# A change to a kernel

A Trainium2 kernel in Tile. Each change is traced through the code before it is run; then its result is given, and at the end why.

## The inputs

From the reference program:

~~~python
D_MODEL = 1024
BATCH = 1
SEQ = 512
DEPTH = 2
A_HEADS = 4
A_HEAD_DIM = 256
A_WIDTH = A_HEADS * A_HEAD_DIM
A_CHUNK = 64
CONV_WIDTH = 4
B_GROUPS = 4
B_GROUP_DIM = 256
B_WIDTH = B_GROUPS * B_GROUP_DIM
POOL_WINDOWS = (2, 4, 8, 16)
C_HEADS = 16
C_HEAD_DIM = 64
C_WIDTH = C_HEADS * C_HEAD_DIM
KV_RANK = 256
IDX_HEADS = 4
IDX_DIM = 64
TOP_K_MAX = 256
Q_BLOCK = 128
NUM_BUCKETS = 32
MAX_DISTANCE = 128
EPS = 1e-6
N_EVEN = (DEPTH + 1) // 2
N_ODD = DEPTH // 2
EVEN_SPLITS = (A_WIDTH, A_WIDTH, A_WIDTH, A_WIDTH, A_WIDTH, 2 * A_HEADS, B_WIDTH, B_WIDTH)
EVEN_IN = sum(EVEN_SPLITS)
ODD_SPLITS = (C_WIDTH, KV_RANK, IDX_HEADS * IDX_DIM, IDX_DIM, IDX_HEADS, C_WIDTH)
ODD_IN = sum(ODD_SPLITS)
N_MIXERS = 2
N_HEADS = 16
HEAD_DIM = 64
ATTN_WIDTH = N_HEADS * HEAD_DIM
A_KV_HEADS = 2
A_WINDOW = 128
B_KV_HEADS = 2
CMP_BLOCK = 32
CMP_STRIDE = 16
CMP_HIDDEN = 256
SEL_BLOCK = 64
SEL_TOPK = 16
SEL_LOCAL = 2
B_WINDOW = 512
REL_BUCKETS = 32
REL_MAX_DIST = 1024
def setup_inputs(seed=0):
    out = dict(first_inputs(seed))
    for name, value in second_inputs(seed + 1).items():
        if name != "x":
            out[name + "_2"] = value
    return out
def setup_inputs(seed=0):
    import zlib
    import numpy as np
    out = dict(_drawn_inputs(seed))
    spreads = {}
    factors = {'e_g_head': 5.278,
     'e_s_pool': 6.232,
     'o_norm': 4.941,
     'o_g_kv': 8.0,
     'o_g_q': 8.0,
     'o_g_k': 8.0,
     'attn_norm_2': 6.037,
     'a_b_qkv_2': 24.584,
     'a_sinks_2': 64.0,
     'a_b_o_2': 22.432,
     'b_cmp_pos_2': 200.0,
     'rel_table_2': 4.307,
     'ffn_norm_2': 8.0,
     'ffn_w_gu_2': 3.24,
     'ffn_w_down_2': 3.22,
     'b_w_in_2': 8.0,
     'b_cmp_w1_2': 8.0,
     'b_cmp_w2_2': 8.0,
     'b_w_o_2': 8.0}
    for name, (base, spread) in spreads.items():
        noise = np.random.default_rng([zlib.crc32(name.encode()), seed]).standard_normal(out[name].shape)
        drawn = base * np.exp(spread * noise) if base else spread * noise
        out[name] = jnp.asarray(drawn.astype(out[name].dtype))
    for name, factor in factors.items():
        out[name] = (out[name] * factor).astype(out[name].dtype)
    return out
~~~

## The kernel

This version passes the check below. Parts that the changes do not touch are left out, as marked.

~~~python
from contextlib import ExitStack
from itertools import chain
import numpy as np
import concourse.bass as bass
import concourse.tile as tile
from concourse import mybir
from concourse._compat import with_exitstack
F32 = mybir.dt.float32
F32R = mybir.dt.float32r
BF16 = mybir.dt.bfloat16
AF = mybir.ActivationFunctionType
ALU = mybir.AluOpType
AX = mybir.AxisListType.X
P = 128
# ... lines 15 to 21 left out
def f32(ap):
    return ap.bitcast(F32)
@with_exitstack
def kernel_body(ctx: ExitStack, tc: tile.TileContext, a: dict, out: bass.AP, upto: int = 9, start: int = 1):
# ... lines 26 to 30 left out
    wg = ctx.enter_context(tc.tile_pool(name="wg", bufs=1))
# ... lines 32 to 34 left out
    nar = ctx.enter_context(tc.tile_pool(name="nar", bufs=4))
# ... lines 36 to 44 left out
    def V(name, i=0, n=1, rows=slice(None)):
        o = VEC[name][0] + i
        return vec[rows, o:o + n]
    def C(name, i=0, n=None, rows=slice(None)):
        o, w = CST[name]
        return cst[rows, o + i:o + (w if n is None else i + n)]
# ... lines 51 to 63 left out
    banks = ctx.enter_context(tc.tile_pool(name="banks", bufs=1, space=bass.MemoryType.PSUM))
# ... lines 65 to 68 left out
        return banks.tile([P, T], F32, tag=f"b{i}", name=name)
    def set_banks(**roles):
# ... lines 71 to 73 left out
        psum["dense"] = psum["mm"]
    def use_mm(*roles):
        psum["mm"] = psum["dense"] + [i for r in roles for i in psum[r]]
    def ps_mm(name):
        return bank(min(psum["mm"], key=used.index), name)
    def ps_at(name, role="at"):
# ... lines 80 to 91 left out
        raw, = wtile("raw", 1024, F32, ("raw",))
# ... lines 93 to 111 left out
        pe.matmul(ps, wh, xh, start=first, stop=False)
        pe.matmul(ps, wh, xl, start=False, stop=False)
        pe.matmul(ps, wl, xh, start=False, stop=last)
    def dense(src, xh, xl, name="mm", M=P, w=None, mid=None, among=()):
# ... lines 116 to 129 left out
        with tc.issue_after(mid().ins) if mid else ExitStack():
# ... lines 131 to 181 left out
    def open_layer(name, raw, hl, tmps, roles, tw=T, weng=None):
        wpool["l"] = weng or [dve]
        es = ExitStack()
        set_banks(**roles)
        if raw or hl:
            wpool["ext"] = es.enter_context(tc.tile_pool(name=name + "w", bufs=1))
        wpool["raw"], wpool["hl"], wpool["nraw"], wpool["nhl"] = raw, hl, -1, -1
        lp = es.enter_context(tc.tile_pool(name=name, bufs=1))
        tp = es.enter_context(tc.tile_pool(name=name + "t", bufs=tmps))
        def tmp(nm, w=T):
            return tp.tile([P, tw], F32, tag="t", name=nm)[:, :w]
        return es, lp, tmp
# ... lines 194 to 209 left out
    def norm_split(n, k, gname, goff=0):
# ... lines 211 to 214 left out
        dve.scalar_tensor_tensor(l, X[k], g, f32(h), op0=ALU.mult, op1=ALU.subtract)
# ... lines 216 to 224 left out
    def rsqrt_cols(ps, scale, eps, n):
        v = nar.tile([P, 16], F32, tag="rv", name="rv")
        dve.tensor_scalar(v[:, :n], ps, scale, eps, op0=ALU.mult, op1=ALU.add)
# ... lines 228 to 243 left out
    def norm_bcast(n):
        pb, last = bcast_cols(lambda b: n.rtm[:, b:b + 1].to_broadcast([P, P]), "nrb")
# ... lines 246 to 256 left out
    def even():
        es, lp, tmp = open_layer("l1", 1, 3, 13, dict(mm=4, at=4), T + 16)
# ... lines 259 to 273 left out
        def proj(m, M=P, name="pj", mid=None, among=()):
            return dense(a["w_even"][m - 1], n.xh, n.xl, name, M, mid=mid, among=among)
        hg = lp.tile([P, 8], F32, name="hg")
        dve.tensor_scalar(hg, V("e_g_head", 0, 8), 0.5, None, op0=ALU.mult)
        hs = lp.tile([P, 8], F32, name="hs")
        dve.tensor_scalar(hs, V("e_s_pool", 0, 8), 0.5, None, op0=ALU.mult)
# ... lines 280 to 287 left out
        use_mm("at")
        gi, gf, ls, gF, gg, gM = (tmp("g4")[0:4] for j in range(6))
        ones4 = C("ones", 0, 1, rows=slice(0, 4)).to_broadcast([4, T])
        sc = dram.tile([4, T], F32, name="mscr")
        gcol = lp.tile([P, 32], F32, name="gcol")
        def gates(gt):
            for g, bias, o in ((gi, "b_i", 0), (gf, "b_f", 4)):
# ... lines 295 to 297 left out
                dve.tensor_scalar(g, ps[:4], V(bias, rows=slice(0, 4)), None, op0=ALU.add)
# ... lines 299 to 302 left out
            dve.tensor_tensor_scan(gF, ones4, ls, 0.0, op0=ALU.mult, op1=ALU.add)
            dve.tensor_sub(gg, gi, gF)
            dve.tensor_tensor_scan(gM, ones4, gg, 0.0, op0=ALU.mult, op1=ALU.max)
# ... lines 306 to 314 left out
        def conv_silu(ps, m, h, l):
# ... lines 316 to 320 left out
            for j in range(1, 4):
                dve.scalar_tensor_tensor(c, pre[:, 1 + j:1 + j + T], V("conv", j * 16 + m), c,
                                         op0=ALU.mult, op1=ALU.add)
            th = tmp("th")
            act.activation(th, c, AF.Tanh, scale=0.5)
            dve.scalar_tensor_tensor(th, th, 1.0, c, op0=ALU.add, op1=ALU.mult)
            split(h, l, th)
        def silu2(ps):
# ... lines 329 to 333 left out
            dve.scalar_tensor_tensor(s, th, 1.0, z, op0=ALU.add, op1=ALU.mult)
# ... lines 335 to 346 left out
        def v_tile_gates():
# ... lines 348 to 364 left out
            for b in range(NB):
                r = n.rtm[:, b:b + 1]
                dve.tensor_scalar(gt[:, b], pv[b][:, 256:], r, None, op0=ALU.mult)
# ... lines 368 to 390 left out
        def scores(h, r):
# ... lines 392 to 395 left out
            W = []
            for b in range(NB):
# ... lines 398 to 407 left out
                dve.scalar_tensor_tensor(wf, ps, 1.0 / 64, D, op0=ALU.mult, op1=ALU.mult)
                wh = lp.tile([P, w], F32R, tag=f"wh{b}", name="wh")
# ... lines 410 to 417 left out
        def values(h, r, W, so):
            vh, vl = r["v"]
            A = []
            ss = tmp("ss")
            for i in range(2):
                ps = ps_at("num")
                for b in range(NB):
                    vs = slice(i * P, (i + 1) * P)
                    mm3(ps[:, b * P:], vh[:, b, vs], vl[:, b, vs], *W[b], b == 0, b == NB - 1)
                av = tmp("av")
                dve.scalar_tensor_tensor(av, so[i], 1.0, ps, op0=ALU.add, op1=ALU.mult)
                A.append(av)
                if i == 0:
                    act.activation(ss, av, AF.Square)
                else:
                    s2 = tmp("cv")
                    act.activation(s2, av, AF.Square)
                    dve.tensor_add(ss, ss, s2)
            pq = ps_at("nq")
            among = []
            for x, of in enumerate((r["sum"], ss)):
                for b in range(NB):
                    among.append(lambda b=b, x=x, of=of: pe.matmul(
                        pq[:, 8 * x + 2 * b:8 * x + 2 * b + 2], of[:, b * P:(b + 1) * P], ones2, start=True, stop=True))
            pool_in(h, 0, [lambda: None] * 4 + among)
            nq = nar.tile([P, 16], F32, tag="nq", name="nq", bufs=2)
            dve.tensor_copy(nq, pq[:, :16])
            d = nar.tile([P, 4], F32, tag="den", name="den")
            dve.scalar_tensor_tensor(d, nq[:, 0:8:2], -1.0, nq[:, 0:8:2], op0=ALU.mult, op1=ALU.max)
            dve.tensor_max(d, d, gcol[:, 16 + h:32:4])
            dve.tensor_mul(d, d, d)
            dve.tensor_scalar(d, d, 4 * EPS, None, op0=ALU.mult)
            v = nar.tile([P, 4], F32, tag="hv", name="hv")
            dve.scalar_tensor_tensor(v, nq[:, 8:16:2], 1.0 / 256, d, op0=ALU.mult, op1=ALU.add)
            R = nar.tile([P, 4], F32, tag="hr", name="hr")
            pool.tensor_tensor(R, v, mhalf[:, :4], op=ALU.pow)
            pb = bcast_cols(lambda b: R[:, b:b + 1].to_broadcast([P, P]), "hrb")[0]
            RBh = tmp("RBh")
            act.copy(RBh, pb)
            return A, RBh
# ... lines 458 to 461 left out
        def finish_a(h, A, RBh, sz):
            for i in range(2):
                m = 2 * h + i
                dve.scalar_tensor_tensor(A[i], A[i], hg[:, m:m + 1], RBh, op0=ALU.mult, op1=ALU.mult)
# ... lines 466 to 470 left out
        def pool_in(g, i, among=()):
# ... lines 472 to 486 left out
            dve.scalar_tensor_tensor(q, cur[:, 16:], 1.0 / win, u[:, 16:], op0=ALU.mult, op1=ALU.subtract)
# ... lines 488 to 495 left out
        def pool_out(g, i):
# ... lines 497 to 504 left out
            dve.scalar_tensor_tensor(t, ps, hs[:, m:m + 1], s, op0=ALU.mult, op1=ALU.mult)
# ... lines 506 to 538 left out
        for h in range(4):
            more = h < 3
            W = scores(h, R[h])
# ... lines 542 to 547 left out
            A, RBh = values(h, R[h], W, so)
# ... lines 549 to 567 left out
            wo += wout(h)
        run_steps(wo, [a["w_odd"][m] for m in (4, 2)])
        es.close()
        return nx
    rsc = []
    ahead = const.tile([16, P], F32, name="ahead")
    pool.memset(ahead, -NEG)
    tab = const.tile([32, 2, 16], F32, name="tab")
    nc.scalar.dma_start(tab, a["tables"])
    def bias_rows(tmp, after=None):
        with tc.issue_after(after.ins) if after is not None else ExitStack():
            write_bias(tmp)
    def write_bias(tmp):
        for i in range(2):
            oh = tmp("oh")[:32]
            nc.scalar.dma_start(oh, a["onehot"][:, i])
            ps = ps_at("rb")
            pe.matmul(ps[:16], tab[:, i], oh, start=True, stop=True)
            rv = tmp("rv")[:16]
            act.activation(rv, ps[:16], AF.Identity, scale=-1.0)
            sc = dram.tile([P, 16, 640], F32, name=f"rsc{i}")
            sv = sc.rearrange("p h z -> h p z")
            nc.scalar.dma_start(sv[:, :, :T], rv[:, None, :].to_broadcast([16, P, T]))
            nc.scalar.dma_start(sv[:, :, T:], ahead[:, None, :].to_broadcast([16, P, P]))
            rsc.append(sc)
    def strip_ap(i, h, nh, x0, w):
        s = rsc[i]
        return bass.AP(tensor=s.tensor, offset=s.offset + 127 + x0 + h * 640,
                       ap=[[16 * 640 - 1, P], [640, nh], [1, w]])
    def attend(half, lp, qk, strip, probs, mask=None, gate=None, lbufs=2):
        i0 = 2 * half
        W0, nb = (i0 + 1) * P, i0 + 2
        W = 2 * W0 + P
        LL = lp.tile([P, W], F32, tag=f"L{half}", name="L", bufs=lbufs)
        sm = nar.tile([P, 8], F32, tag="sm", name="sm", bufs=8)
        Ls, lgs = [], []
        for ii in range(2):
            i, S = i0 + ii, W0 + ii * P
            if ii == 0 or half:
                bank = ps_at("lg", "lg")
            lg = bank[:, 0:S] if half or not ii else bank[:, P:P + S]
            masked = mask is not None and mask[i] is not None
            qk(lg, i, S, not masked)
            if masked:
                pe.matmul(lg, identb, mask[i], start=False, stop=True)
            lgs.append(lg)
        for ii, lg in enumerate(lgs):
            L = LL[:, ii * W0:ii * W0 + lg.shape[1]]
            dve.tensor_tensor_reduce(L, lg, strip[:, (1 - ii) * P:], 1.0, -NEG, op0=ALU.add, op1=ALU.min,
                                     accum_out=sm[:, ii:ii + 1])
            act.activation(L, L, AF.Exp, scale=-1.0, bias=sm[:, ii:ii + 1], accum_out=sm[:, 2 + ii:3 + ii])
# ... lines 619 to 625 stand in the diff
                (dve if ii == half else pool).tensor_scalar(Ls[ii], Ls[ii], sm[:, 4 + ii:5 + ii], gate(i0 + ii),
                                                            op0=ALU.mult, op1=ALU.mult)
        yield
        ph, pl = probs()
        order = [(b, ii) for b in range(nb) for ii in range(2) if ii or b < nb - 1]
        for o in range(0, len(order), 4):
            pt = ps_at("pt")
            blocks = order[o:o + 4]
            for x, (b, ii) in enumerate(blocks):
                pe.transpose(pt[:, x * P:(x + 1) * P], Ls[ii][:, b * P:(b + 1) * P], ident)
            w = len(blocks) * P
            d = slice(o * P, o * P + w)
            act.copy(ph[:, d], pt[:, :w])
            dve.tensor_sub(pl[:, d], pt[:, :w], f32(ph[:, d]))
        yield
    def prob_tiles(lp, half, heads, bufs):
        W = 3 * P if half == 0 else 7 * P
        return [lp.tile([P, heads, W], F32R, tag=f"p{x}{half}", name="p" + x, bufs=bufs) for x in "hl"]
    def attend_values(dst, half, vv, probs, start, stop):
        nb = 2 * half + 2
        for b in range(nb):
            w = P if b == nb - 1 else 256
            for x, p in enumerate(probs):
                pe.matmul(dst[:, :, 256 - w:], vv(b), p[:, :, 256 * b:256 * b + w], start=start and x + b == 0,
                          stop=stop and x == 1 and b == nb - 1)
    def qk2r(qd, k, half):
        def f(lg, i, S, stop):
            o = (i - 2 * half) * P
            pe.matmul(lg, qd[:, 0, o:o + P], k[:, :S], start=True, stop=False)
            pe.matmul(lg, qd[:, 1, o:o + P], k[:, :S], start=False, stop=stop)
        return f
    def qk2(q, k):
        def f(lg, i, S, stop):
            bs = slice(i * P, (i + 1) * P)
            pe.matmul(lg, q[:, bs], k[0][:, :S], start=True, stop=False)
            pe.matmul(lg, q[:, bs], k[1][:, :S], start=False, stop=stop)
        return f
    def stack_heads(qs, t, eng):
        for r in range(2):
            hi, lo = slice(64 * r, 64 * r + 64), slice(64 - 64 * r, 128 - 64 * r)
            act.copy(qs[r][hi], t[hi])
            eng.tensor_sub(qs[r][lo], t[hi], f32(qs[r][hi]))
    def gather_pair(p, o, half, tmp):
        t = tmp("ol")
        act.copy(t[0:64], p[64:128])
        for r in range(2):
# ... lines 672 to 678 stand in the diff
                    lp.tile([P, T], F32R, tag="rl", name=name + "l", bufs=9))
        def evac(ps):
            t = tmp("ev")
            dve.tensor_mul(t, ps, n.RB)
            return t
        def proj(m, done):
            def run(w):
                ps = ps_mm("pj")
                for k, _ in enumerate(parts(ps, w, n.xh, n.xl)):
                    if k < KD - 1:
                        yield
                done(ps)
                yield
            return (lambda: wload(a["w_odd"][m], 1024)), run
        gqk = lp.tile([P, 1], F32, name="gqk")
        dve.scalar_tensor_tensor(gqk, V("o_g_q"), -0.125, V("o_g_k"), op0=ALU.mult, op1=ALU.mult)
        zero = C("zero").to_broadcast([P, T])
        Z = {}
        def index_keys(pk):
            ki = Z["ki"] = rt("ki")
            kf = tmp("kf")
            dve.tensor_mul(kf[0:64], pk[0:64], n.RB[0:64])
            dve.tensor_mul(kf[64:128], pk[0:64], n.RB[0:64])
            split(ki[0], ki[1], kf)
            wt = Z["wt"] = tmp("wt")
            dve.tensor_mul(wt[0:4], pk[64:68], n.RB[64:68])
        wi = lp.tile([P, 16], F32, name="wi")
        def index_weights():
            pw = ps_at("wi")
            for b in range(NB):
                pe.transpose(pw[:, 4 * b:4 * b + 4], Z["wt"][0:4, b * P:(b + 1) * P], ident[:4, :4])
            dve.tensor_scalar(wi, pw[:, :16], 1.0 / 16, None, op0=ALU.mult)
        qi = []
        def index_query(ps):
            t = evac(ps)
            r = rt("qi")
            stack_heads(r, t, (dve, dve)[len(qi) // 2])
            qi.extend(r)
        def score_tiles():
            l0 = lp.tile([P, 384], F32, tag="L0", name="s0", bufs=2)
            l1 = lp.tile([P, 896], F32, tag="L1", name="s1", bufs=2)
            return {1: l0[:, :256], 2: l1[:, 512:], 3: l1[:, :512]}
        bufA, bufB = score_tiles(), score_tiles()
        def score(i, h):
            S = (i + 1) * P
            sc = bufA[i]
            ps = ps_at("is")[:, :S]
            for x in range(2):
                pe.matmul(ps, qi[h][:, i * P:S], Z["ki"][x][:, :S], start=x == 0, stop=x == 1)
            r = tmp("rl", S)
            act.activation(r, ps, AF.Relu)
            dve.scalar_tensor_tensor(sc, r, wi[:, 4 * i + h:4 * i + h + 1], sc if h else zero[:, :S],
                                     op0=ALU.mult, op1=ALU.add)
# ... lines 732 to 735 left out
        def topk(*blocks):
# ... lines 737 to 739 left out
                    src, dst = cur[i]
                    m8 = nar.tile([P, 8], F32, tag="m8", name="m8")
                    dve.max(m8, src)
                    dve.match_replace(dst, m8, src, SENT)
                    cur[i] = dst, src
                yield
            for i in blocks:
                masks[i] = lp.tile([P, (i + 1) * P], BF16, name=f"mask{i}")
                dve.tensor_scalar(masks[i], cur[i][0], -2e38, 2.0 ** 100, op0=ALU.is_gt, op1=ALU.mult)
        cs = []
        ckv = []
        def latent(ps):
            t = evac(ps)
            cs.append(t)
            if len(cs) == 1:
                Z["ss"] = tmp("ss")
                act.activation(Z["ss"], t, AF.Square)
            else:
                s2 = tmp("s2")
                act.activation(s2, t, AF.Square)
                dve.tensor_add(Z["ss"], Z["ss"], s2)
        def latent_stat():
            ps = ps_at("cst")
            for b in range(NB):
                pe.matmul(ps[:, 2 * b:2 * b + 2], Z["ss"][:, b * P:(b + 1) * P], ones2, start=True, stop=True)
            Z["rc"] = rsqrt_cols(ps[:, 0:8:2], 1.0 / 256, EPS, NB)
        def latent_norm():
            rc = Z["rc"]
            pb = bcast_cols(lambda b: rc[:, b:b + 1].to_broadcast([P, P]), "crb")[0]
            for j in range(2):
                dve.scalar_tensor_tensor(cs[j], cs[j], V("o_g_kv", j), pb, op0=ALU.mult, op1=ALU.mult)
                r = rt("ckv")
                split(r[0], r[1], cs[j], pool)
                ckv.append(r)
        def head_scale(ps, name, pre):
            sm = nar.tile([P, 16], F32, tag="hs", name="hs")
            tt = [tmp(name) for x in range(2)]
            for x in range(2):
                act.copy(tt[x], ps[x])
            for x in range(2):
                sq = tmp("hsq")
                if pre is None:
                    act.activation(sq, tt[x], AF.Square)
                else:
                    for y in range(2):
                        act.activation(sq[:, 256 * y:256 * y + 256], tt[x][:, 256 * y:256 * y + 256], AF.Square,
                                       scale=pre[:, 2 * x + y:2 * x + y + 1])
                dve.tensor_reduce(sm[:, 8 * x:8 * x + 8], sq.rearrange("p (h d) -> p h d", d=64), axis=AX, op=ALU.add)
            r = rsqrt_cols(sm, 1.0 / 64, EPS, 16)
            if pre is not None:
                r4 = r[:, :16].rearrange("p (b h) -> p b h", b=NB)
# ... lines 791 to 797 stand in the diff
            def run():
                tiles = Z[src, g]
                ps = ps_at("tf")
                for b in range(NB):
                    pe.transpose(ps[:, b * P:(b + 1) * P], tiles[b][:, j * P:(j + 1) * P], ident)
                r = rt(src)
                if scale is None:
                    split(r[0], r[1], ps)
                else:
                    for x in range(2):
                        hi, lo = slice(64 * x, 64 * x + 64), slice(64 - 64 * x, 128 - 64 * x)
                        act.activation(r[x][hi], ps[hi], AF.Identity, scale=scale[hi])
                        dve.scalar_tensor_tensor(r[x][lo], ps[hi], scale[hi], f32(r[x][hi]), op0=ALU.mult,
                                                 op1=ALU.subtract)
                dst.setdefault(g, []).append(r)
            return run
        def mid(item, fns):
            def run(w):
                for i, x in enumerate(item[1](w)):
                    if i in fns:
                        fns[i]()
                    yield
            return item[0], run
        def latent_tm(ps, w):
            for b in range(NB):
                d = ps[b // 2][:, b % 2 * 256:b % 2 * 256 + 256]
                for k in range(2):
                    bs, o = slice(b * P, (b + 1) * P), k * 256
                    pe.matmul(d, ckv[k][0][:, bs], w[0](o, 256), start=k == 0, stop=False)
                    pe.matmul(d, ckv[k][0][:, bs], w[1](o, 256), start=False, stop=False)
                    pe.matmul(d, ckv[k][1][:, bs], w[0](o, 256), start=False, stop=k == 1)
                yield b
        def keys(g):
            def run(w):
                ps = [ps_mm("pk") for x in range(2)]
                for b in latent_tm(ps, w):
                    if b == NB - 1:
                        Z["kt", g] = head_scale(ps, "kt", None)
                    yield
            return (lambda: wload(a["w_uk"][g], 512)), run
        def values(g):
            def run(w):
                ps = [ps_mm("pv") for x in range(2)]
                v = vv[g] = lp.tile([P, NB, 4, P], F32R, tag="vv", name="vv", bufs=2)
                for b in latent_tm(ps, w):
                    if b % 2:
                        p4 = ps[b // 2].rearrange("p (b h d) -> p b h d", b=2, d=64)
                        act.copy(v[:, b - 1:b + 1, :, 0:64], p4)
                        dve.tensor_sub(v[:, b - 1:b + 1, :, 64:], p4, f32(v[:, b - 1:b + 1, :, 0:64]))
                    yield
            return (lambda: wload(a["w_uv"][g], 512)), run
        def queries(g):
            def run(ch):
                ps = [ps_mm("pq") for x in range(2)]
                for k in range(KD):
                    w = [c(k % 4 * 256, 256) for c in ch[k // 4]]
                    for b in range(NB):
                        d = ps[b // 2][:, b % 2 * 256:b % 2 * 256 + 256]
                        bs = slice(b * P, (b + 1) * P)
                        pe.matmul(d, n.xh[k][:, bs], w[0], start=k == 0 and b % 2 == 0, stop=False)
                        pe.matmul(d, n.xh[k][:, bs], w[1], start=False, stop=False)
                        pe.matmul(d, n.xl[k][:, bs], w[0], start=False, stop=k == KD - 1 and b % 2 == 1)
                        if k == KD - 1 and b == NB - 1:
                            Z["qt", g] = head_scale(ps, "qt", n.rtm)
                        if b % 2:
                            yield
            return (lambda: [wload(a["w_oq"][g, j], 1024) for j in range(2)]), run
        th = {}
        def zgate(m):
            def done(ps):
                z = evac(ps)
                t = th[m] = lp.tile([P, T], F32, tag="th", name="th", bufs=6)
                act.activation(t, z, AF.Tanh, scale=0.5)
                dve.scalar_tensor_tensor(t, t, 1.0, z, op0=ALU.add, op1=ALU.mult)
            return proj(5 + m, done)
        nx = Norm()
        Y = []
        def out_part(g, c):
            def run(w):
                for m in range(4 * c, 4 * c + 4):
                    ps = ps_mm("wo")
                    for k in range(2):
                        o = (m % 4 * 2 + k) * P
                        mm3(ps, w[0](o, P), w[1](o, P), Y[2 * g + k][0], Y[2 * g + k][1], k == 0, k == 1)
                        if k == 0:
                            yield
                    add_res(m, ps)
                    if g == 3:
                        norm_add(nx, m, "attn_norm", 0)
                    yield
            return (lambda: wload(a["w_oout"][g, c], 1024)), run
        with tc.manual_schedule(engines={pe.engine}):
            w = [wload(a["w_odd"][m], 1024) for m in (4, 2)]
            ps = [ps_mm("pj") for m in range(2)]
            for k0, k1 in ((0, KD - 1), (KD - 1, KD)):
                for m, M in enumerate((68, P)):
                    for k in range(k0, k1):
                        mm3(ps[m][:M], w[m][0](k * P, M), w[m][1](k * P, M), n.xh[k], n.xl[k], k == 0, k == KD - 1)
            def q_t(g, j):
                return to_feature("qt", qT, g, None, j)
# ... lines 898 to 910 stand in the diff
            n.RB
            index_keys(ps[0])
            index_query(ps[1])
            f.fill(5)
            index_weights()
            top = topk(1)
            def rounds(k):
                for _ in range(k):
                    next(top, None)
            for h in range(4):
                score(1, h)
                f.fill(1)
            rounds(4)
            for i in (2, 3):
                for h in range(4):
                    score(i, h)
                    f.fill(1)
                    rounds(1)
            f.fill(3)
            latent_stat()
            for i in range(13):
                f.fill(1)
                rounds(1)
                if i == 2:
                    latent_norm()
            top = chain(top, topk(2, 3))
            for _ in range(56):
                f.fill(1)
                rounds(1)
            rounds(100)
            use_mm()
            units = [(0, j, half, r) for half in range(2) for j in range(2) for r in range(2)] + [(g, j, half, r) for g in range(1, 4) for j in range(2) for half in range(2) for r in range(2)]
            live, po, O, qd, pr = [], {}, {}, {}, {}
            def query_twice(s):
                if s in qd or s >= len(units) or len(qT.get(units[s][0], ())) <= units[s][1]:
# ... lines 946 to 957 stand in the diff
                    stp = lp.tile([P, w], F32, tag=f"stp{half}", name="stp", bufs=2)
                    nc.sync.dma_start(stp, strip_ap(0, 4 * g + 2 * j + r, 1, T - w, w))
                    def probs(s=s, half=half):
                        pr[s] = prob_tiles(lp, half, 1, 1)
                        return [p[:, 0] for p in pr[s]]
                    live.append(attend(half, lp, qk2r(qd.pop(s), kT[g][j][r], half), stp, probs,
# ... lines 964 to 970 stand in the diff
                    if r == 0:
                        po[g, j, half] = ps_at("po", "po")
                    attend_values(po[g, j, half][:, None, 256 * r:256 * r + 256], half,
                                  lambda b: vv[g][:, b, 2 * j + r], pr.pop(u), True, True)
                    if r:
                        if (g, j) not in O:
                            O[g, j] = lp.tile([P, T], F32, tag="o", name="o", bufs=2)
                        o, p = O[g, j], po[g, j, half]
                        gather_pair(p, o, half, tmp)
                        if half:
                            dve.scalar_tensor_tensor(o, o, 0.5, th[2 * g + j], op0=ALU.mult, op1=ALU.mult)
                            y = rt("y")
                            split(y[0], y[1], o, pool)
                            Y.append(y)
                if 2 <= s < len(units) + 2:
                    next(live[s - 2])
                f.fill(2.0 if s < 24 else 1.7)
            use_mm("lg", "po")
            f.fill(1000)
            run_steps([(l, lambda w, g=g: [None for _ in g(w)]) for l, g in [out_part(3, c) for c in range(2)]],
                      [a["w_aqkv"][m] for m in (8, 9)])
        es.close()
        return nx
    def token_values(vf, vv):
        ps = ps_at("tv")
        for b in range(NB):
            pe.transpose(ps[:, b * P:(b + 1) * P], vf[:, b * P:(b + 1) * P], ident)
        src = ps.rearrange("p (b h d) -> p b h d", b=NB, d=64)
        act.copy(vv[:, :, :, 0:64], src)
        dve.tensor_sub(vv[:, :, :, 64:], src, f32(vv[:, :, :, 0:64]))
    def dup_keys(kf, g, mk, tmp):
        t = tmp("kd")
        src = kf[64 * g:64 * g + 64]
        dve.tensor_copy(t[0:64], src)
        dve.tensor_copy(t[64:128], src)
        d = mk()
        split(d[0], d[1], t)
        return d
    def wout_part(arr, g, Y, kt, last, nx, gname, goff, bias=None):
        per = 8 // kt
        def step(c, w):
            h, l = w
            for j in range(per):
                ps = ps_mm("wo")
                for k in range(kt):
                    o = (j * kt + k) * P
                    mm3(ps, h(o, P), l(o, P), Y[k][0], Y[k][1], k == 0, k == kt - 1)
                m = per * c + j
                if bias is not None:
                    dve.scalar_tensor_tensor(X[m], ps, V(bias, m), X[m], op0=ALU.add, op1=ALU.add)
                else:
# ... lines 1022 to 1025 left out
    def swa(n):
        es, lp, tmp = open_layer("l3", 1, 2, 8, dict(mm=2, at=2, lg=2, po=2), weng=[pool])
# ... lines 1028 to 1037 left out
        dve.tensor_scalar(nsk, V("sinks", 0, 16), -1.0, None, op0=ALU.mult)
# ... lines 1039 to 1051 left out
        def keys(t):
            dve.tensor_scalar(t, t, V("a_b_qkv", 8), -0.125, op0=ALU.add, op1=ALU.mult)
            kd.extend(dup_keys(t, g, lambda: rt("kd"), tmp) for g in range(2))
        def values(t):
            dve.tensor_scalar(t, t, V("a_b_qkv", 9), None, op0=ALU.add)
            Q["v"] = t
# ... lines 1058 to 1064 left out
        def out_part(g, c):
            def run(w):
                h, l = w
                for m in (2 * c, 2 * c + 1):
                    ps = ps_mm("wo")
                    for k in range(4):
                        o = (m % 2 * 4 + k) * P
                        mm3(ps, h(o, P), l(o, P), Y[4 * g + k][0], Y[4 * g + k][1], k == 0, k == 3)
                        if k < 3:
                            yield
                    if g == 0:
                        dve.scalar_tensor_tensor(X[m], ps, V("a_b_o", m), X[m], op0=ALU.add, op1=ALU.add)
                    else:
                        add_res(m, ps)
                        norm_add(nx, m, "ffn_norm", 0)
                    yield
            return (lambda: wload(a["w_ao"][g, c], 1024)), run
        def unit(j, r, half):
            h, k, q = 2 * j + r, kd[j // 4], Q[j]
            lg = ps_at("lg", "lg")
            LL = lp.tile([P, T + 2], F32, tag="L", name="L", bufs=4)
            sm = nar.tile([P, 8], F32, tag="sm", name="sm", bufs=8)
            S0 = P if half == 0 else 256
            pool.tensor_copy(LL[:, S0:S0 + 258:257], nsk[:, h:h + 1].to_broadcast([P, 2]))
            where = ((0, S0), (S0, 256))
            for ii, (c0, S) in enumerate(where):
                i = 2 * half + ii
                bs, ks = slice(i * P, (i + 1) * P), slice(max(i - 1, 0) * P, (i + 1) * P)
                d = lg[:, c0:c0 + S]
                pe.matmul(d, q[r][:, bs], k[0][:, ks], start=True, stop=False)
                pe.matmul(d, q[r][:, bs], k[1][:, ks], start=False, stop=True)
            for ii, (c0, S) in enumerate(where):
                dve.tensor_tensor_reduce(LL[:, c0 + ii:c0 + ii + S], lg[:, c0:c0 + S], strip[:, h, 256 - S:], 1.0, -NEG,
                                         op0=ALU.add, op1=ALU.min, accum_out=sm[:, ii:ii + 1])
            dve.tensor_scalar(sm[:, 0:2], sm[:, 0:2], nsk[:, h:h + 1], None, op0=ALU.min)
            for ii, (c0, S) in enumerate(where):
                L = LL[:, c0 + ii:c0 + ii + S + 1]
                act.activation(L, L, AF.Exp, scale=-1.0, bias=sm[:, ii:ii + 1], accum_out=sm[:, 2 + ii:3 + ii])
            dve.reciprocal(sm[:, 6:8], sm[:, 2:4])
            for ii, (c0, S) in enumerate(where):
                L = LL[:, c0 + ii:c0 + ii + S]
                dve.tensor_scalar(L, L, sm[:, 6 + ii:7 + ii], None, op0=ALU.mult)
# ... lines 1107 to 1116 left out
        def pair_values(j, half):
            po = ps_at("po", "po")
            dst = po.rearrange("p (r c) -> p r c", r=2)
# ... lines 1120 to 1126 left out
            gather_pair(po, O[j], half, tmp)
# ... lines 1128 to 1131 left out
        with tc.manual_schedule(engines={pe.engine}):
            use_mm("lg")
            f = Filler([query(j) for j in range(8)] + [out_part(0, c) for c in range(4)])
# ... lines 1135 to 1144 left out
            for ps, done in zip(kv, (keys, values)):
# ... lines 1146 to 1167 left out
            last = [out_part(1, c) for c in range(4)]
            run_steps([(l, lambda w, g=g: [None for _ in g(w)]) for l, g in last], [a["w_gu0"][m] for m in (0, 1)])
        es.close()
        return nx
    def ffn(n, layer, gname, goff, after):
        es, lp, tmp = open_layer(f"f{layer}", 2, 4, 8, dict(mm=6, at=2))
        H = []
        nx = Norm()
        def hidden(j):
# ... lines 1177 to 1182 left out
            dve.scalar_tensor_tensor(th, th, 1.0, g, op0=ALU.add, op1=ALU.mult)
            u = tmp("u")
            dve.tensor_mul(u, pu, n.RB)
            dve.scalar_tensor_tensor(u, th, 0.5, u, op0=ALU.mult, op1=ALU.mult)
# ... lines 1187 to 1204 left out
        def down_out(k0, k1):
# ... lines 1206 to 1224 left out
            def rms(c, wd):
                pb, _ = bcast_cols(lambda b: nx.stat[:, b:b + 1].to_broadcast([P, P]), "nrb", wd // P, ps_mm)
# ... lines 1227 to 1270 left out
        es.close()
        return nx
    def nsa(n):
        es, lp, tmp = open_layer("l4", 0, 1, 5, dict(mm=1, at=3, lg=2, po=2), weng=[dve, pool])
# ... lines 1275 to 1292 left out
        def blocks(ps, kind):
# ... lines 1294 to 1301 left out
            for half in range(2):
# ... lines 1303 to 1305 left out
                for g in range(2):
                    pos = V("pos", 16 * kind + 8 * half, 8)
                    dve.tensor_add(zv[:, :, g, 0:31], Zv[:, :, g, half:half + 31],
                                   pos[:, :, None].to_broadcast([P, 8, 31]))
# ... lines 1310 to 1313 left out
        def hidden_bank(kind):
            Z["p", kind] = ps_at("hp", "po")
# ... lines 1316 to 1328 left out
        def gelu(kind, hp):
# ... lines 1330 to 1334 left out
            dve.tensor_scalar(s, s, 0.044715, 1.0, op0=ALU.mult, op1=ALU.add)
            dve.tensor_mul(s, s, x)
            act.activation(s, s, AF.Tanh, scale=0.7978845608028654)
            dve.scalar_tensor_tensor(s, s, 1.0, x, op0=ALU.add, op1=ALU.mult)
# ... lines 1339 to 1389 left out
                raw = lp.tile([P, 7 * P], F32, tag="L1", name="vgr", bufs=3)[:, :608]
# ... lines 1391 to 1395 left out
        def out_values_gates(b, ps):
            Gf = G.rearrange("p b h c -> p b (h c)")
            if b == 0:
                Z["hr"] = nar.tile([P, 16], F32, tag="hrt", name="hrt", bufs=1)
                dve.tensor_scalar(Z["hr"][:, :NB], n.rtm[:, :NB], 0.5, None, op0=ALU.mult)
            src, r = ps[:, :256].rearrange("p (h d) -> p h d", d=64), n.rtm[:, b:b + 1]
            act.activation(vv[:, b, :, 0:64], src, AF.Identity, scale=r)
            dve.scalar_tensor_tensor(vv[:, b, :, 64:], src, r, f32(vv[:, b, :, 0:64]), op0=ALU.mult, op1=ALU.subtract)
            act.activation(Gf[:, b], ps[:, 256:], AF.Tanh, scale=Z["hr"][:, b:b + 1])
            if b == NB - 1:
                Gf = G.rearrange("p b h c -> p (b h c)")
                dve.tensor_scalar(Gf, Gf, 1.0, 0.5, op0=ALU.add, op1=ALU.mult)
                for b in range(NB):
                    dve.tensor_scalar(G[:, b, :, 0], G[:, b, :, 0], C("valid", b, 1), None, op0=ALU.mult)
# ... lines 1410 to 1436 left out
        def cmp_probs(g, cb):
# ... lines 1438 to 1440 left out
            sm = nar.tile([P, 64], F32, tag="cs", name="cs", bufs=2)
            dve.tensor_reduce(sm[:, 0:16], L4, axis=AX, op=ALU.min)
            pool.tensor_sub(L4, L4, sm[:, 0:16, None].to_broadcast([P, 16, 32]))
            act.activation(L, L, AF.Exp, scale=-1.0)
            dve.tensor_reduce(sm[:, 16:32], L4, axis=AX, op=ALU.add)
            dve.reciprocal(sm[:, 32:48], sm[:, 16:32])
            dve.tensor_mul(sm[:, 32:48].rearrange("p (i h) -> p i h", i=NB),
                           sm[:, 32:48].rearrange("p (i h) -> p i h", i=NB), G[:, :, 4 * g:4 * g + 4, 0])
            pool.tensor_mul(L4, L4, sm[:, 32:48, None].to_broadcast([P, 16, 32]))
# ... lines 1450 to 1458 left out
        def out_part(g, c):
            def run(w):
                h, l = w
                for m in (2 * c, 2 * c + 1):
                    ps = ps_mm("wo")
                    for k in range(4):
                        o = (m % 2 * 4 + k) * P
                        mm3(ps, h(o, P), l(o, P), Y[4 * g + k][0], Y[4 * g + k][1], k == 0, k == 3)
                        if k < 3:
                            yield
                    add_res(m, ps)
                    if g == 1:
                        norm_add(nx, m, "ffn_norm", 8)
                    yield
            return (lambda: wload(a["w_bo"][g, c], 1024)), run
        use_mm("lg", "po")
        with tc.manual_schedule(engines={pe.engine}):
# ... lines 1476 to 1481 left out
            f = Filler([proj(2, key), proj(3, key)] + [call(lambda: hidden_bank(0))]
                       + [x for c in range(4) for x in (values_gates(c), hidden(0, c))]
                       + [query(0, 0), hidden(1, 0), call(lambda: hidden_t(0)), query(0, 1), hidden(1, 1), call(compressed_keys), hidden(1, 2), hidden(1, 3)]
                       + [query(g, j) for g in range(1, 4) for j in range(2)] + [out_part(0, c) for c in range(4)])
# ... lines 1486 to 1492 left out
            def keys(g):
                kk[g] = [dup_keys(t, g, lambda: rt("kd"), tmp) for t in kf]
            f.fill(8)
            keys(0)
            st = {0: strips(0)}
            def pair_values(u):
                j, br, half = u // 4, u // 2 % 2, u % 2
                if br == 0:
                    po[half] = ps_at("po", "po")
                attend_values(po[half].rearrange("p (r c) -> p r c", r=2), half, lambda b: vv[:, b, 2 * br + j // 4],
                              pr.pop(u), br == 0, False)
            def pair_end(j, half):
                g, p, c = j // 2, po[half], slice(256 * half, 256 * half + 256)
# ... lines 1506 to 1519 left out
            live, po, O, pc, pr = [], {}, {}, {}, {}
# ... lines 1521 to 1527 left out
            for s in range(64 + 8):
                if s < 64:
# ... lines 1530 to 1533 left out
                    if s == 27:
                        keys(1)
# ... lines 1536 to 1565 left out
            use_mm("lg", "po")
            f.fill(1000)
            run_steps([(l, lambda w, g=g: [None for _ in g(w)]) for l, g in [out_part(1, c) for c in range(4)]],
                      [a["w_gu1"][m] for m in (0, 1)])
        es.close()
# ... lines 1571 to 1576 left out
    else:
        es, _, tmp = open_layer("b", 0, 0, 4, dict(mm=1, at=2))
        bias_rows(tmp)
        es.close()
# ... lines 1581 to 1612 left out
def _tiles(w, kt=None):
    K, O = w.shape
# ... lines 1615 to 1621 left out
def _mov(w, kt, f):
    K, O = w.shape
# ... lines 1624 to 1716 left out
~~~

## The check

Each version is built for the chip and then run in the instruction-level simulator with its race detector on. The run must end, and the outputs must be finite and agree with the reference within bounds. A version can fail by a data race, a semaphore race, a deadlock, NaN or inf, wrong values, a read of memory that it has not written, or a refusal by the build. The simulator fills memory that was never written with NaN and refuses most reads of bytes that still belong to an earlier tile. Tile gives a tile its slot at its first write; tiles of one tag take their slots in the order in which the code first writes them, while other ready work may be reordered; a deadlock over slots is found when the kernel is built. The race detector takes semaphore waits and drains, with what follows from them, as order. Queue order serves between TensorE's matmuls and transposes, except in the row-tile case below; on another engine it does not order a compute instruction's write after an earlier compute instruction's read, whatever the distance. It also counts as data races, when nothing orders them, two engines on one PSUM bank and 32-partition quadrant, reads included; two matmuls from different row tiles of one tiling mode into one bank and quadrant; and two Pool instructions in which different Q7 cores both read or both write the same 16 partitions, the cores being counted from each operand's start partition. A wait on an engine's compute instruction covers its earlier compute instructions. Most reads of SBUF or PSUM bytes last written under another tensor's name are refused, padding included.

## Change 1, to the kernel above

~~~diff
--- before.py
+++ after.py
@@ -619,7 +619,7 @@
             Ls.append(L)
         dve.reciprocal(sm[:, 4:6], sm[:, 2:4])
         if gate is None:
-            dve.tensor_scalar(Ls[0], Ls[0], sm[:, 4:5], None, op0=ALU.mult)
+            pool.tensor_scalar(Ls[0], Ls[0], sm[:, 4:5], None, op0=ALU.mult)
             act.activation(Ls[1], Ls[1], AF.Copy, scale=sm[:, 5:6])
         else:
             for ii in range(2):
@@ -672,7 +672,7 @@
             c = slice(256 * r, 256 * r + 256)
             dve.tensor_add(o[64 * r:64 * r + 64, 256 * half:256 * half + 256], p[0:64, c], t[0:64, c])
     def odd(n):
-        es, lp, tmp = open_layer("l2", 0, 0, 5, dict(mm=2, at=2, lg=2, po=2), weng=[pool])
+        es, lp, tmp = open_layer("l2", 0, 0, 8, dict(mm=2, at=2, lg=2, po=2), weng=[pool])
         use_mm("lg", "po")
         def rt(name):
             return (lp.tile([P, T], F32R, tag="rh", name=name + "h", bufs=9),
@@ -791,7 +791,7 @@
                 dve.tensor_mul(r4, r4, pre[:, 0:NB, None].to_broadcast([P, NB, 4]))
             for x in range(2):
                 t8 = tt[x].rearrange("p (h d) -> p h d", d=64)
-                dve.tensor_mul(t8, t8, r[:, 8 * x:8 * x + 8, None].to_broadcast([P, 8, 64]))
+                pool.tensor_mul(t8, t8, r[:, 8 * x:8 * x + 8, None].to_broadcast([P, 8, 64]))
             return [t[:, o:o + 256] for t in tt for o in (0, 256)]
         kT, qT, vv = {}, {}, {}
         def to_feature(src, dst, g, scale, j):
@@ -898,13 +898,13 @@
             def k_t(g, j):
                 return to_feature("kt", kT, g, gqk, j)
             f = Filler([proj(3, index_query), proj(0, latent), proj(1, latent), queries(0), keys(0), zgate(0),
-                        mid(zgate(1), {2: q_t(0, 0), 5: q_t(0, 1)}), mid(zgate(2), {1: k_t(0, 0), 5: k_t(0, 1)}),
-                        values(0), zgate(3), zgate(4), zgate(5),
-                        keys(1), mid(queries(1), {11: k_t(1, 0), 15: k_t(1, 1)}), values(1), keys(2),
-                        mid(queries(2), {0: q_t(1, 0), 12: q_t(1, 1), 13: k_t(2, 0), 15: k_t(2, 1)}), values(2),
-                        mid(out_part(0, 0), {4: q_t(2, 0)}), mid(out_part(0, 1), {2: q_t(2, 1)}), keys(3),
-                        mid(queries(3), {10: k_t(3, 0), 11: k_t(3, 1)}), values(3),
-                        mid(out_part(1, 0), {2: q_t(3, 0), 4: q_t(3, 1)}), zgate(6), out_part(1, 1), zgate(7),
+                        zgate(1), mid(zgate(2), {1: q_t(0, 0), 5: q_t(0, 1)}),
+                        values(0), mid(zgate(3), {1: k_t(0, 0), 5: k_t(0, 1)}), zgate(4), zgate(5),
+                        queries(1), keys(1), values(1), mid(keys(2), {0: q_t(1, 0), 3: k_t(1, 0)}),
+                        mid(queries(2), {8: q_t(1, 1), 10: k_t(1, 1), 13: k_t(2, 0), 15: k_t(2, 1)}), values(2),
+                        mid(out_part(0, 0), {6: q_t(2, 0)}), mid(out_part(0, 1), {6: q_t(2, 1)}), queries(3), keys(3),
+                        mid(values(3), {2: q_t(3, 0)}), mid(out_part(1, 0), {3: k_t(3, 0), 7: k_t(3, 1)}),
+                        mid(zgate(6), {1: q_t(3, 1)}), out_part(1, 1), zgate(7),
                         out_part(2, 0), out_part(2, 1)])
             n.rtm
             f.fill(7)
@@ -946,12 +946,14 @@
                     return
                 g, j, half, r = units[s]
                 rows = slice(64 * r, 64 * r + 64)
-                t = qd[s] = lp.tile([P, 2, 256], F32R, tag="qd", name="qd", bufs=2)
+                t = qd[s] = lp.tile([P, 2, 256], F32R, tag="qd", name="qd", bufs=3)
                 for y in range(2):
                     for x in range(2):
-                        pool.tensor_copy(t[64 * x:64 * x + 64, y], qT[g][j][y][rows, 256 * half:256 * half + 256])
+                        nc.sync.dma_start(f32(t[64 * x:64 * x + 64, y]), f32(qT[g][j][y][rows, 256 * half:256 * half + 256]))
+            query_twice(0)
             for s in range(len(units) + 3):
                 query_twice(s)
+                query_twice(s + 1)
                 if s < len(units):
                     g, j, half, r = units[s]
                     w = 256 * (half + 1)
@@ -964,7 +966,7 @@
                                        masks, lbufs=2))
                     next(live[s])
                 f.fill(2 if s < 24 else 1.4)
-                query_twice(s + 1)
+                query_twice(s + 2)
                 if s >= 3:
                     u = s - 3
                     g, j, half, r = units[u]
~~~

### Trace

1. The diff, hunk by hunk.
 - (a) `attend`, `gate is None`: scaling of `Ls[0]` (SBUF, tag `L0`/`L1`) moves from `dve` to `pool`.
 - (b) `open_layer("l2", ...)`: tag `t` goes from 5 slots to 8, 2 KiB each.
 - (c) `head_scale`: the in-place multiply of `t8` by broadcast `r` moves to `pool`.
 - (d) The `Filler` list: queries and keys swap places, and the `mid` hooks that call `q_t`/`k_t` move. This touches tags `rh`/`rl` (9 slots), `t`, the `mm` and `at` banks, and `Z`, `qT`, `kT`.
 - (e) `query_twice`: tag `qd` goes from 2 slots to 3; four `pool.tensor_copy` become four `nc.sync.dma_start` through `f32(...)`; there are extra calls for units 0, s+1 and s+2.

2. Hunk (a). `Ls[0]` is a slice of `LL`, an `lp` tile in SBUF, and `sm[:, 4:5]` is SBUF. GpSimd therefore touches no PSUM. All operands start at partition 0, so each core stays on its own 16 partitions. The reciprocal producing `sm[:, 4:6]` is on VectorE and the Exp on ScalarE; Tile tracks both tiles and inserts the waits. The later reader is `pe.transpose(... Ls[ii] ...)`, again a tracked access. Closed.

3. Hunk (c). `tt[x]` is filled by `act.copy(tt[x], ps[x])`, so the multiply reads SBUF, not PSUM. `r` comes from `rsqrt_cols` in `nar`. The zero-step broadcast operand on Pool has the same form as `pool.tensor_mul(L4, L4, sm[:, 32:48, None].to_broadcast(...))`. Every operand starts at partition 0. The Square into `sq` reads `tt[x]` before the in-place write, a tracked write-after-read. Closed.

4. Hunk (d), step counts. `proj` yields 8 times with KD=8, `queries` 8*4/2=16, `keys` and `values` 4, `out_part` 4*2=8. `mid` runs its hook after the item's step i. Cumulative ends of the new list: proj 24, queries0 40, keys0 44, zgate0..2 68, values0 72, zgate3..5 96, queries1 112, keys1 116, values1 120, keys2 124, queries2 140, values2 144, out00 152, out01 160, queries3 176, keys3 180, values3 184, out10 192, zgate6 200, out11 208, zgate7 216, out20 224, out21 232. Fills before the unit loop: 7+5+4+8+3+13+56 = 96, exactly through zgate5. Each trip then fills 2+2.0 for s<24, so trip s starts at 96+4s.

5. Could a hook read `Z[src, g]` before it exists, or a unit pop a missing `qd` or `kT`? By hand:
 - g=0: queries0 sets `Z["qt",0]` at 40; hooks at 62 and 66. keys0 sets 44; hooks at 74 and 78. All precede the loop.
 - g=1: sources at 112 and 116; `qT` at 121 and 133, `kT` at 124 and 135. Unit 8 starts at 128; unit 12 (j=1) at 144.
 - g=2: sources at 140 and 124; `kT` at 138 and 140, `qT` at 151 and 159. Unit 16 starts at 160, unit 20 at 176.
 - g=3: sources at 176 and 180; `qT` at 183, `kT` at 188 and 192, `qT[3][1]` at 194. Unit 24 starts at 192. Unit 28 comes after four more trips, each of at least two steps even if fractions were dropped, so at 200 or later.
 Hook indices stay inside their items: 0 and 3 in keys2, 2 in values3, 7 in out10. No lookup misses.
 
6. Does tag `rh`/`rl` ever need more than 9 slots held by readers that come later on the manually ordered TensorE? `ki` and two `qi` are finished after the scores, by step 27. The two `ckv` live until 184.
 - s=6: `ckv` 2, `kT0_1`, `qT1_0`, then `kT1_0`: 5.
 - s=9: `qT1_1` at 133, then `query_twice(11)` ends `qT1_0`, then `kT1_1`.
 - s=10: `ckv` 2, `kT1_0`, `kT1_1`, `qT1_1`, `Y0`, `kT2_0`, `Y1`, `kT2_1`: exactly 9.
 - s=13: `kT1_0` ended with unit 11 and `qT1_1` with the copy for unit 15; `qT2_0` at 151 makes 8.
 - s=14: `Y2` makes 9.
 - s=15, step 159: unit 15's scores have ended `kT1_1`, and out01's step i=6 issues the last read of `Y0` before the hook. `qT2_1` makes 8.
 - s=21 to 24: `kT2_1`, `Y2`, `Y3`, `qT3_0`, `Y4`, `kT3_0`, `kT3_1`, `qT3_1`: at most 8.
 The tag fills twice, but each further tile waits only on readers already issued. No cycle.

7. Tag `t`, 8 slots. The tiles TensorE holds are `qt` and `kt`, two each, both kept until the j=1 hook. The worst point is step 124: `qt1` 2, `kt1` 2 and new `kt2` 2, plus up to two `hsq`, which VectorE's reduce frees. That is 8, with the last two independent of TensorE. At 140, `qt1` and `kt1` are gone (133, 135). At 180, `qt3` and `kt3` make 4. `ev`, `ol` and `s2` are freed by non-TensorE readers. With the old 5 slots the peak of 6 would have stuck; `open_layer("l2", 0, 0, 8, ...)` answers it.

8. Banks and other tags. `queries`, `keys`, `values` and `out_part` take `ps_mm` banks one item after another; hooks use `ps_at("tf")` in the `at` role. A hook inside queries2 thus opens no group in its accumulating banks. `vv` has 2 slots: `vv[2]` is first written at step 142 in s=11, after unit 7's values in s=10; `vv[3]` at 182 in s=21, after unit 15's in s=18. `Y` readiness: out00 starts at 145, while `Y0` and `Y1` exist by s=10 (138); out10 starts at 185, after s=18. The weight order queries then keys already occurs at queries0/keys0, but `Filler` and `wload` are left out, so look-ahead is not tested.

9. Hunk (e), lifetimes. At s=0: unit 0 before the loop, unit 1 before `pop(0)`, unit 2 after the fill: three tiles, three slots. At s=1: unit 3 takes the slot of tile 0, whose matmuls were issued by `next(live[0])`. Middle, s=10: unit 12 takes tile 9's slot. Last: `s >= len(units)` returns at 32. After `pop(s)` no later call names s again, so nothing is made twice. When `qT[1]` is not yet there the call returns; unit 8 is made in s=6 after step 122.

10. The DMAs. The four writes cover rows 0:64 and 64:128 of y=0 and y=1, so all of `t` is written under its own name. The partition shift lies in each AP's dim 0, and rows are 1 KiB contiguous. The DMA page of the Trainium skill says casts are SWDGE-only and a float32r destination always casts; the `f32(...)` views on both sides make these plain copies, legal on Sync. That page also says two DMAs are not ordered by their queue; here the four have disjoint destinations, and the matmuls and slot reuse have Tile's completion waits. Does the value stay valid float32r? The source was written as F32R by `split`, so the bits are already rounded. Whether the builder insists that a float32r operand's producer is typed F32R is not settled by any printed line; the Trainium skill does not say.

11. Space: tag `t` grows by 3*2 KiB and `qd` by 2 KiB, 8 KiB per partition. The global pools are left out, so no total can be formed. The printed `lp`/`tp` tags of this layer come to about 118 KiB.

12. Weighing. The lookups, slot counts, banks and engine rules all close. The riskiest new access is the DMA into `qd` feeding a float32r matmul, closed by `nc.sync.dma_start(f32(t[...]), f32(qT[...]))` with its full coverage and tracked waits. What remains is refusal by the build, over space or operand typing, and neither is shown. A pass is forecast.

Verdict before the run: it passes the check (chance of passing: 73 in 100).

### Result

The version passed the check. It also gave the right result on a Trainium2 chip.

## Why change 1 passed

A near version deadlocked:

~~~text
DeadlockException: Deadlock detected!
Tile stp_6379 (needed by I-6380, InstDMACopy from kernel.py::961) is waiting for a slot of tag 'stp0' of pool 'l2' (bufs=2); all of that tag's slots are held by stp_6018, stp_6096.
Tile L_5940 (needed by I-5950, InstCustomDveAnt from kernel.py::616) is waiting for a slot of tag 'L1' of pool 'l2' (bufs=2); all of that tag's slots are held by L_5735, L_5809.
Tile kt_5912 (needed by I-5914, InstTensorCopy from kernel.py::778) is waiting for a slot of tag 't' of pool 'l2t' (bufs=5); all of that tag's slots are held by kt_5717, kt_5718, kt_5911, qt_5624, qt_5625.
[cut]
~~~

From that version to this one:

~~~diff
--- before.py
+++ after.py
@@ -673,5 +673,5 @@
             dve.tensor_add(o[64 * r:64 * r + 64, 256 * half:256 * half + 256], p[0:64, c], t[0:64, c])
     def odd(n):
-        es, lp, tmp = open_layer("l2", 0, 0, 5, dict(mm=2, at=2, lg=2, po=2), weng=[pool])
+        es, lp, tmp = open_layer("l2", 0, 0, 8, dict(mm=2, at=2, lg=2, po=2), weng=[pool])
         use_mm("lg", "po")
         def rt(name):
~~~

The place most open to breaking is tag `t` at filler step 124, the end of `keys(2)`. The new order leaves the `k_t(1, 0)` hook at index 3 of `keys(2)`, after `head_scale`, and `q_t(1, 1)` and `k_t(1, 1)` at indices 8 and 10 of `queries(2)`. `to_feature` reads all four `tiles[b]`, so both `qt` and both `kt` tiles of g=1 stay live until those later transposes. `head_scale` then asks for two more `kt`: six tiles, plus up to two `hsq`. `open_layer("l2", 0, 0, 8, ...)` gives eight slots.

The near version differs only in that count. Its message fits exactly: with `bufs=5`, tag `t` is held by `qt_5624`, `qt_5625`, `kt_5717`, `kt_5718`, `kt_5911`, and `kt_5912` waits as the sixth. The transposes that would free the first four stand later in TensorE's manual order. The waits on `L_5940` and `stp_6379` likely follow from this; the cut message does not show the link to TensorE.

Before the change, hooks 11 and 15 of `queries(1)` freed g=1's `kt` before `keys(2)`, so only four tiles were held for TensorE there, and the fifth slot was left for `hsq`. The deciding rule, tag slots against a manually fixed TensorE order, comes from the code and the message.

The trace in hindsight. The forecast was right. Step 7 decided it: "With the old 5 slots the peak of 6 would have stuck" is what the message shows, and its list of held tiles matches the step's count of two `qt1`, two `kt1` and the new `kt2`. One sentence of step 7 is too narrow: TensorE also reads the tag `t` tiles `wt` (in `index_weights`) and `ss` (in `latent_stat`), but both are read before the unit loop and do not touch the peak. The recount gives 96 steps before the unit loop, the nine live tiles of step 6, and about 118 KiB in step 11. Steps 4 to 9 rest on how the left-out `Filler` counts a fill. The pass settles the doubts left open in steps 8, 10 and 11: weight look-ahead, the DMA-written F32R operand, and space.

To carry over. When producers and their transposes are moved within a manually ordered TensorE stream, count the tiles of each shared tag that wait for a later TensorE reader, at the moment the next producer writes, against that tag's `bufs`.
